# A change to a kernel

A Trainium2 kernel in Tile. Each change is traced through the code before it is run; then its result is given, and at the end why.

## The inputs

From the reference program:

~~~python
D_MODEL = 1024
BATCH = 1
SEQ = 512
DEPTH = 1
GRID_W = 64
DILATED_GROUPS = ((128, 1), (512, 4), (2048, 16))
N_GROUPS_A = len(DILATED_GROUPS)
HEADS_PER_GROUP_A = 8
HEAD_DIM_A = 64
N_HEADS_A = N_GROUPS_A * HEADS_PER_GROUP_A
GROUP_WIDTH_A = HEADS_PER_GROUP_A * HEAD_DIM_A
A_QKV_WIDTH = 3 * N_HEADS_A * HEAD_DIM_A
BAND_BLK = 64
N_HEADS_B = 8
N_KV_B = 2
GQA_GROUP_B = N_HEADS_B // N_KV_B
HEAD_DIM_B = 128
B_Q_WIDTH = N_HEADS_B * HEAD_DIM_B
B_KV_WIDTH = N_KV_B * HEAD_DIM_B
ROPE_THETA = 10000.0
Q_BLOCK = 128
N_BRANCHES = 2
GATE_WIDTH = N_BRANCHES * D_MODEL
IN_WIDTH = A_QKV_WIDTH + B_Q_WIDTH + 2 * B_KV_WIDTH + GATE_WIDTH
N_BUCKETS = 32
MAX_DISTANCE = 1024
D_FF = 2816
EPS = 1e-6
NEG_INF = -1e30
kernel_name = 'hybrid_dilated_axial_gqa_macaron'
_drawn_inputs = setup_inputs
def setup_inputs(seed: int = 0) -> dict:
    key = jax.random.key(seed)
    ks = jax.random.split(key, 24)
    f32 = jnp.float32
    def w(k, shape, fan_in):
        return jax.random.normal(k, shape, f32) * (fan_in ** -0.5)
    def gain(k, shape):
        return 1.0 + 0.05 * jax.random.normal(k, shape, f32)
    L, D = DEPTH, D_MODEL
    return {
        'x': jax.random.normal(ks[0], (BATCH, SEQ, D), f32),
        'ffn1_norm': gain(ks[1], (L, D)),
        'ffn1_w1': w(ks[2], (L, D, D_FF), D),
        'ffn1_w3': w(ks[3], (L, D, D_FF), D),
        'ffn1_w2': w(ks[4], (L, D_FF, D), D_FF),
        'mix_norm': gain(ks[5], (L, D)),
        'w_in': w(ks[6], (L, D, IN_WIDTH), D),
        'b_gate': 0.02 * jax.random.normal(ks[7], (L, GATE_WIDTH), f32),
        'q_norm': gain(ks[8], (L, HEAD_DIM_B)),
        'k_norm': gain(ks[9], (L, HEAD_DIM_B)),
        'rel_bias': 0.5 * jax.random.normal(ks[10], (N_BUCKETS, N_HEADS_A), f32),
        'w_branch_a': w(ks[11], (L, GROUP_WIDTH_A, D), GROUP_WIDTH_A),
        'w_branch_b': w(ks[12], (L, B_Q_WIDTH, D), B_Q_WIDTH),
        'w_out': w(ks[13], (L, D, D), D),
        'ffn2_norm': gain(ks[14], (L, D)),
        'ffn2_w1': w(ks[15], (L, D, D_FF), D),
        'ffn2_w3': w(ks[16], (L, D, D_FF), D),
        'ffn2_w2': w(ks[17], (L, D_FF, D), D_FF),
        'final_norm': gain(ks[18], (D,)),
    }
def setup_inputs(seed=0):
    import zlib
    import numpy as np
    out = dict(_drawn_inputs(seed))
    spreads = {}
    factors = {'mix_norm': 7.809, 'b_gate': 8.0, 'q_norm': 8.0, 'k_norm': 8.0, 'ffn2_norm': 2.898}
    for name, (base, spread) in spreads.items():
        noise = np.random.default_rng([zlib.crc32(name.encode()), seed]).standard_normal(out[name].shape)
        drawn = base * np.exp(spread * noise) if base else spread * noise
        out[name] = __import__('jax').numpy.asarray(drawn.astype(out[name].dtype))
    for name, factor in factors.items():
        out[name] = (out[name] * factor).astype(out[name].dtype)
    return out
~~~

## The kernel

This version passes the check below.

~~~python
import math
from contextlib import ExitStack
import numpy as np
import concourse.bass as bass
import concourse.bacc as bacc
import concourse.tile as tile
from concourse import mybir
from concourse.bass_utils import run_bass_kernel_spmd
F32 = mybir.dt.float32
F32R = mybir.dt.float32r
AF = mybir.ActivationFunctionType
ALU = mybir.AluOpType
PSUM = bass.MemoryType.PSUM
DRAM = bass.MemoryType.DRAM
AHEAD = 2
GAP_X = 23
GAP_V = 4
GAP_S = 2
GAP_B = 1
LAG = 1
T = 512
D = 1024
NK = 8
FF = 2816
NF = 22
EPS = 1e-6
GRID_W = 64
N_BUCKETS = 32
MAX_DISTANCE = 1024
NEG = -1e30
V0, V1, V2 = 383, 255, 255
NV = V0 + V1 + V2
HD_A = 64
HD_B = 128
G_FFN1, G_MIX, G_FFN2, G_FIN, G_BG = 0, 8, 16, 24, 32
GP = 896
NP = GP + 1024
def tile_at(li):
    if li < 4:
        return 256 * li, (256 if li < 3 else 128), (0 if li < 3 else 64)
    return GP + 256 * (li - 4), 256, 256
def f32(t):
    return t.bitcast(F32)
class Layer:
    def __init__(self, ctx, tc, a):
        self.tc, self.nc, self.a = tc, tc.nc, a
        ctx.enter_context(tc.manual_schedule(engines={mybir.EngineType.PE}))
        pool = lambda n, **k: ctx.enter_context(tc.tile_pool(name=n, **k))
        self.dram = pool("dram", bufs=1, space=DRAM)
        self.cst = pool("cst", bufs=1)
        self.wp = pool("wp", bufs=3)
        self.tmp = pool("tmp", bufs=4)
        self.psm = pool("psm", bufs=4, space=PSUM)
        self.psa = pool("psa", bufs=4, space=PSUM)
        nc = self.nc
        c = self.cst
        self.x = [c.tile([128, T], F32, name=f"x{d}") for d in range(NK)]
        self.par = c.tile([128, 48], F32, name="par")
        nc.scalar.dma_start(self.par, a["par"])
        self.ident = c.tile([128, 128], F32, name="ident")
        self.ones = c.tile([128, 1], F32, name="ones")
        nc.vector.memset(self.ones, 1.0)
        self.mhalf = c.tile([128, 4], F32, name="mhalf")
        nc.vector.memset(self.mhalf, -0.5)
        nc.scalar.activation(self.ones, self.ones, AF.Copy)
        self.r = c.tile([128, 8], F32, name="r")
        self.R = c.tile([128, T], F32, name="R")
        self.acc = c.tile([128, T], F32, name="acc")
        self.open_h()
        self.gate_d = self.dram.tile([16, 128, T], F32, name="gate_d")
        self.items = ([("v", g) for g in range(3)] + [("qk", h) for h in range(4)] + [("g", j) for j in range(6)]
                      + [("b", 0), ("g", 6), ("g", 7), ("b", 1), ("b", 2)] + [("g", j) for j in range(8, 16)])
        span = {"v": ("wav", 4), "qk": ("waq", 6), "g": ("wg", 1), "b": ("wb", 4)}
        self.order = [("w13a", i) for i in range(2 * NF)] + [("w2a", i) for i in range(NF)]
        for kind, n in self.items:
            name, m = span[kind]
            self.order += [(name, m * n + i) for i in range(m)]
        self.order += [("wab", i) for i in range(12)] + [("wo", i) for i in range(8)]
        self.order += [("w13b", i) for i in range(2 * NF)] + [("w2b", i) for i in range(NF)]
        self.ready, self.used = [], 0
    def open_h(self):
        self.hctx = ExitStack()
        hp = self.hctx.enter_context(self.tc.tile_pool(name="hp", bufs=1, side="right", reuse_waits="tile"))
        self.hH = [hp.tile([128, T], F32R, name=f"hH{d}") for d in range(NK)]
        self.hL = [hp.tile([128, T], F32R, name=f"hL{d}") for d in range(NK)]
    def split(self, dst_pool, src, shape, tagH, tagL):
        nc = self.nc
        H = dst_pool.tile(shape, F32R, tag=tagH, name=tagH)
        L = dst_pool.tile(shape, F32R, tag=tagL, name=tagL)
        nc.scalar.copy(H, src)
        nc.vector.tensor_sub(L, src, f32(H))
        return H, L
    def prefetch(self):
        name, n = self.order[len(self.ready)]
        raw = self.wp.tile([128, 1024], F32, tag="wr", name="wr")
        self.nc.sync.dma_start(raw, self.a[name][n])
        self.ready.append(self.split(self.wp, raw, [128, 1024], "wh", "wl"))
    def weights(self, name, n):
        assert self.order[self.used] == (name, n), (self.order[self.used], name, n)
        while len(self.ready) < min(len(self.order), self.used + 1 + AHEAD):
            self.prefetch()
        self.used += 1
        return self.ready[self.used - 1]
    def mm3(self, out, lH, lL, rH, rL, start, stop):
        mm = self.nc.tensor.matmul
        mm(out, lH, rH, start=start, stop=False)
        mm(out, lH, rL, start=False, stop=False)
        mm(out, lL, rH, start=False, stop=stop)
    def bank(self):
        return self.psm.tile([128, T], F32, tag="mm", name="mm")
    def aux(self, name):
        return self.psa.tile([128, T], F32, tag="aux", name=name)
    def feat(self, name, n, done):
        ps = self.bank()
        H, L = self.weights(name, n)
        for k in range(NK):
            s = slice(128 * k, 128 * k + 128)
            self.mm3(ps, H[:, s], L[:, s], self.hH[k], self.hL[k], k == 0, k == NK - 1)
            if k == NK - 1:
                done(ps)
            yield
    def pair(self, name, done):
        ws = [self.weights(name, c) for c in range(2)]
        banks = [self.bank() for _ in ws]
        for k in range(NK):
            s = slice(128 * k, 128 * k + 128)
            for c, (H, L) in enumerate(ws):
                self.mm3(banks[c], H[:, s], L[:, s], self.hH[k], self.hL[k], k == 0, k == NK - 1)
                if k == NK - 1:
                    done[c](banks[c])
                yield
    def token(self, name, n, toks, done):
        banks = [self.bank() for _ in toks]
        for c in range(4):
            H, L = self.weights(name, n + c)
            for j, (b, tok) in enumerate(zip(banks, toks)):
                for kk in range(2):
                    k = 2 * c + kk
                    s = slice(512 * kk, 512 * kk + 512)
                    self.mm3(b, tok(self.hH[k]), tok(self.hL[k]), H[:, s], L[:, s], k == 0, k == NK - 1)
                    if k == NK - 1:
                        done(j, b)
                    yield
    def block(self, name, n):
        if n % 8 == 0:
            self.cur = self.weights(name, n // 8)
        s = slice(128 * (n % 8), 128 * (n % 8) + 128)
        return self.cur[0][:, s], self.cur[1][:, s]
    def blocks(self, name, rows):
        n = 0
        for pairs, done in rows:
            ps = self.bank()
            for k, pair in enumerate(pairs):
                self.mm3(ps, *self.block(name, n), *pair, k == 0, k == len(pairs) - 1)
                n += 1
            done(ps)
    @staticmethod
    def weave(main, fill):
        for n in main:
            for _ in range(n):
                next(fill, None)
    def norm_h(self, d, g):
        nc = self.nc
        gc = self.par[:, g + d:g + d + 1]
        nc.scalar.activation(self.hH[d], self.x[d], AF.Copy, scale=gc)
        nc.vector.scalar_tensor_tensor(self.hL[d], self.x[d], gc, f32(self.hH[d]), op0=ALU.mult, op1=ALU.subtract)
    def norm_sq(self, d):
        nc = self.nc
        if d == 0:
            nc.scalar.activation(self.acc, self.x[d], AF.Square)
        else:
            sq = self.tmp.tile([128, T], F32, tag="sq", name="sq", bufs=2)
            nc.scalar.activation(sq, self.x[d], AF.Square)
            eng = nc.vector if d >= NK - 2 else nc.gpsimd
            eng.tensor_add(self.acc, self.acc, sq)
    def rpow(self, dst, src, inv):
        nc = self.nc
        n = dst.shape[-1]
        ms = self.tmp.tile([128, 4], F32, tag="ms", name="ms")[:, :n]
        nc.vector.tensor_scalar(ms, src, inv, EPS, op0=ALU.mult, op1=ALU.add)
        nc.gpsimd.tensor_tensor(dst, ms, self.mhalf[:, :n], op=ALU.pow)
    def stat_r(self, parts=None, tiles=range(4)):
        ps = self.aux("stat")
        todo = [(src, i) for src in parts or [self.acc[:, :]] for i in tiles]
        for n, (src, i) in enumerate(todo):
            c = 128 * (i - tiles[0]) if src.shape[-1] < T else 128 * i
            self.nc.tensor.matmul(ps[:, i:i + 1], src[:, c:c + 128], self.ones, start=n == 0, stop=n == len(todo) - 1)
        s = slice(tiles[0], tiles[-1] + 1)
        self.rpow(self.r[:, s], ps[:, s], 1.0 / D)
    def stat_R(self, tiles=range(4)):
        nc = self.nc
        pr = self.aux("rb")
        for i in tiles:
            nc.tensor.transpose(pr[:, 128 * i:128 * i + 128], self.r[:, i:i + 1].to_broadcast([128, 128]), self.ident)
        s = slice(128 * tiles[0], 128 * tiles[-1] + 128)
        nc.scalar.copy(self.R[:, s], pr[:, s])
    def stat_p(self):
        nc = self.nc
        nc.vector.tensor_copy(self.Rp.rearrange("p (r m) -> p r m", r=4), self.R.rearrange("p (m r) -> p r m", r=4))
        pr = self.aux("rps")
        for r in range(4):
            nc.tensor.transpose(pr[:, r:r + 1], self.Rp[0:1, 128 * r:128 * r + 128], self.ident[0:1, 0:1])
        nc.vector.tensor_copy(self.r[:, 4:8], pr[:, 0:4])
    def ffn(self, s, gnext, hooks, out=None):
        nc, tc = self.nc, self.tc
        with tc.tile_pool(name="g", bufs=1, reuse_waits="tile") as gp:
            g, t = [], {}
            def done1(ps):
                t[1] = self.tmp.tile([128, T], F32, tag="t", name="t1")
                nc.vector.tensor_mul(t[1], ps, self.R)
                nc.scalar.activation(t[1], t[1], AF.Silu)
            def done3(ps):
                t3 = self.tmp.tile([128, T], F32, tag="t", name="t3")
                nc.vector.tensor_mul(t3, ps, self.R)
                self.pin = nc.gpsimd.tensor_mul(t3, t[1], t3)
                g.append(self.split(gp, t3, [128, T], f"gH{len(g)}", f"gL{len(g)}"))
            held = []
            def later(fn):
                return lambda ps: fn(ps) if held is None else held.append((fn, ps))
            def up():
                if s == "a":
                    yield from self.pair("w13a", (later(done1), later(done3)))
                for f in range(s == "a", NF):
                    yield from self.feat("w13" + s, 2 * f, later(done1))
                    yield from self.feat("w13" + s, 2 * f + 1, later(done3))
            def down(d, ps):
                nc.vector.scalar_tensor_tensor(self.x[d], ps, 0.5, self.x[d], op0=ALU.mult, op1=ALU.add)
                if out is None:
                    self.norm_h(d, gnext)
                    self.norm_sq(d)
                    return
                self.norm_sq(d)
                nc.scalar.activation(self.x[d], self.x[d], AF.Copy, scale=self.par[:, gnext + d:gnext + d + 1])
            for n, _ in enumerate(up()):
                if n in hooks:
                    hooks[n]()
                    if hooks[n] == self.stat_R:
                        for fn, ps in held:
                            fn(ps)
                        held = None
            rows = [(g, lambda ps, d=d: down(d, ps)) for d in range(NK)]
            if out is None:
                self.blocks("w2" + s, rows)
                return
            self.blocks("w2" + s, rows[:-1])
            d = NK - 1
            ws = [self.block("w2" + s, d * NF + f) for f in range(NF)]
            halves = []
            def tail(hf):
                cs = slice(256 * hf, 256 * hf + 256)
                tiles = range(2 * hf, 2 * hf + 2)
                self.stat_r([self.acc[:, :], halves[hf]], tiles)
                yield
                self.stat_R(tiles)
                for e in range(NK):
                    y = self.x[e][:, cs]
                    (nc.gpsimd if e in (1, 4) else nc.vector).tensor_mul(y, y, self.R[:, cs])
                    (nc.scalar if hf and e % 2 else nc.sync).dma_start(out[e][:, cs], y)
                yield
            first = None
            for hf in range(2):
                cs = slice(256 * hf, 256 * hf + 256)
                ps = self.bank()
                for f in range(NF):
                    self.mm3(ps[:, 0:256], *ws[f], g[f][0][:, cs], g[f][1][:, cs], f == 0, f == NF - 1)
                    if hf and f in (4, 11):
                        next(first)
                xs = self.x[d][:, cs]
                nc.vector.scalar_tensor_tensor(xs, ps[:, 0:256], 0.5, xs, op0=ALU.mult, op1=ALU.add)
                sq = self.tmp.tile([128, 256], F32, tag="sqh", name="sqh", bufs=2)
                nc.scalar.activation(sq, xs, AF.Square)
                nc.scalar.activation(xs, xs, AF.Copy, scale=self.par[:, gnext + d:gnext + d + 1])
                halves.append(sq)
                first = first or tail(0)
            for _ in tail(1):
                pass
    def bias_load(self, bp):
        nc = self.nc
        self.bt = {}
        for k, shape in (("rel_bias", [32, 24]), ("onehot", [32, NV]), ("vmask", [8, NV])):
            self.bt[k] = bp.tile(shape, F32, name=k)
            nc.sync.dma_start(self.bt[k], self.a[k])
        self.bt["v"] = bp.tile([8, NV], F32, name="v")
        self.zd = self.dram.tile([8, 128, NV], F32, name="zd")
        self.vd = self.dram.tile([8, NV], F32, name="vd")
    def bias_rows(self):
        nc = self.nc
        v, o = self.bt["v"], 0
        for g, n in enumerate((V0, V1, V2)):
            ps = self.aux("bps")
            nc.tensor.matmul(ps[:8, :n], self.bt["rel_bias"][:, 8 * g:8 * g + 8], self.bt["onehot"][:, o:o + n], start=True, stop=True)
            nc.vector.scalar_tensor_tensor(v[:, o:o + n], ps[:8, :n], 8.0, self.bt["vmask"][:, o:o + n], op0=ALU.mult, op1=ALU.add)
            o += n
        nc.gpsimd.dma_start(self.vd, v)
    def bias_spread(self, h):
        src = self.vd[h]
        with self.tc.issue_after(self.pin.ins):
            self.nc.gpsimd.dma_start(self.zd[h], bass.AP(tensor=src.tensor, offset=src.offset, ap=[[0, 128], [1, NV]]))
    def stream(self):
        nc = self.nc
        for kind, n in self.items:
            if kind == "v":
                toks = [(lambda t, r=r: t[:, r:T:4]) if n else (lambda t, r=r: t[:, 128 * r:128 * r + 128]) for r in range(4)]
                def done(j, b, g=n):
                    rc = self.r[:, j + (4 if g else 0):j + (5 if g else 1)]
                    if j % 2:
                        nc.vector.tensor_scalar(self.V[g][:, j, :], b, rc, None, op0=ALU.mult)
                    else:
                        nc.scalar.activation(self.V[g][:, j, :], b, AF.Copy, scale=rc)
                yield from self.token("wav", 4 * n, toks, done)
            elif kind == "qk":
                qk = {}
                for j, (part, g) in enumerate([(0, 0), (1, 0), (0, 1), (1, 1), (0, 2), (1, 2)]):
                    def done(ps, part=part, g=g):
                        t = self.ap.tile([128, T], F32, tag="qk", name="qk", bufs=10)
                        if g == 0:
                            nc.vector.tensor_mul(t, ps, self.R)
                        else:
                            nc.vector.tensor_mul(t.rearrange("p (r m) -> p r m", r=4),
                                                 ps.rearrange("p (m r) -> p r m", r=4),
                                                 self.Rp.rearrange("p (r m) -> p r m", r=4))
                        qk[part, g] = t
                    yield from self.feat("waq", 6 * n + j, done)
                self.qk[n] = qk
            elif kind == "g":
                def done(ps, j=n):
                    z = self.tmp.tile([128, T], F32, tag="t", name="z")
                    nc.vector.tensor_mul(z, ps, self.R)
                    nc.sync.dma_start(self.gate_d[j], z)
                yield from self.feat("wg", n, done)
            else:
                toks = [(lambda t, i=i: t[:, 128 * i:128 * i + 128]) for i in range(4)]
                yield from self.token("wb", 4 * n, toks, lambda i, b, grp=n: self.rope(grp, i, b))
            self.past.add((kind, n))
    def until(self, fill, item):
        while item not in self.past:
            next(fill)
    def scores_a(self, hp, res):
        nc, ap, qk = self.nc, self.ap, self.qk[hp]
        W = []
        for h in range(2):
            w = ap.tile([128, T], F32, tag="W", name="W", bufs=3)
            src = self.zd[2 * hp + h]
            nc.sync.dma_start(w[:, 0:256], bass.AP(tensor=src.tensor, offset=src.offset + 127, ap=[[NV - 1, 128], [1, 256]]))
            nc.sync.dma_start(w[:, 256:512].rearrange("p (a c) -> p a c", a=2),
                              bass.AP(tensor=src.tensor, offset=src.offset + V0 + 127, ap=[[NV - 1, 128], [V1, 2], [1, 128]]))
            W.append(w)
        P = [ap.tile([128, NP], F32, tag="P", name="P", bufs=2) for _ in range(2)]
        MX = ap.tile([128, 8, 2], F32, tag="MX", name="MX", bufs=2)
        SO = ap.tile([128, 2, 8, 4], F32, tag="SO", name="SO", bufs=2)
        for pair in range(4):
            banks = [self.aux("S") for _ in range(2)]
            heads = []
            for h in range(2):
                hs, ps, mv = slice(64 * h, 64 * h + 64), banks[h], []
                for u in range(2):
                    li = 2 * pair + u
                    n, o = tile_at(li)[1], 256 * u
                    if li < 3:
                        mv.append((ps[:, o:o + n], qk[0, 0][hs, 64 + 128 * li:192 + 128 * li],
                                   qk[1, 0][hs, 128 * li:128 * li + 256]))
                    elif li == 3:
                        mv += [(ps[64 * e:64 * e + 64, o:o + 128], qk[0, 0][hs, 448 * e:448 * e + 64],
                                qk[1, 0][hs, 384 * e:384 * e + 128]) for e in range(2)]
                    else:
                        c = slice(128 * (li - 4), 128 * (li - 4) + 128)
                        mv += [(ps[:, o + 128 * (g - 1):o + 128 * g], qk[0, g][hs, c], qk[1, g][hs, c]) for g in (1, 2)]
                heads.append(mv)
            for both in zip(*heads):
                for args in both:
                    nc.tensor.matmul(*args, start=True, stop=True)
            for h in range(2):
                for u in range(2):
                    li = 2 * pair + u
                    off, n, w0 = tile_at(li)
                    nc.vector.tensor_tensor_reduce(P[h][:, off:off + n], banks[h][:, 256 * u:256 * u + n], W[h][:, w0:w0 + n],
                                                   HD_A ** -0.5, -3e38, op0=ALU.add, op1=ALU.max,
                                                   accum_out=MX[:, li, h:h + 1])
            yield GAP_S
        for h in range(2):
            nc.vector.tensor_scalar(SO[:, 0, :, h], MX[:, :, h], -1.0, None, op0=ALU.mult)
            for li in range(8):
                off, n, _ = tile_at(li)
                sl = P[h][:, off:off + n]
                nc.scalar.activation(sl, sl, AF.Exp, bias=SO[:, 0, li, h:h + 1], scale=1.0,
                                     accum_out=SO[:, 0, li, 2 + h:3 + h])
        d0 = self.dram.tile([T, 4], F32, name=f"d0_{hp}")
        d1 = self.dram.tile([T, 4], F32, name=f"d1_{hp}")
        nview = lambda d: d[64:448].rearrange("(i p) s -> p i s", p=128)
        pview = lambda d: d.rearrange("(p r) s -> p r s", r=4)
        q = nc.sync
        q.dma_start(nview(d0), SO[:, 0, 0:3, :])
        for e in range(2):
            q.dma_start(d0[448 * e:448 * e + 64], SO[64 * e:64 * e + 64, 0, 3, :])
        q.dma_start(pview(d1), SO[:, 0, 4:8, :])
        q.dma_start(SO[:, 1, 4:8, :], pview(d0))
        q.dma_start(SO[:, 1, 0:3, :], nview(d1))
        for e in range(2):
            q.dma_start(SO[64 * e:64 * e + 64, 1, 3, :], d1[448 * e:448 * e + 64])
        MN = ap.tile([128, 8, 2], F32, tag="MN", name="MN", bufs=2)
        nc.vector.tensor_tensor(MN, SO[:, 0, :, 0:2], SO[:, 1, :, 0:2], op=ALU.min)
        E = ap.tile([128, 2, 8, 2], F32, tag="E", name="E", bufs=2)
        for s in range(2):
            nc.vector.tensor_sub(E[:, s], MN, SO[:, s, :, 0:2])
        nc.scalar.activation(E, E, AF.Exp)
        L = ap.tile([128, 2, 8, 2], F32, tag="L", name="L", bufs=2)
        nc.vector.tensor_mul(L, E, SO[:, :, :, 2:4])
        nc.vector.tensor_add(MN, L[:, 0], L[:, 1])
        nc.vector.reciprocal(MN, MN)
        F = ap.tile([128, 8, 2], F32, tag="F", name="F", bufs=2)
        nc.vector.tensor_mul(F, E[:, 0], MN)
        res += [P, F]
        yield GAP_X
    def values_a(self, hp, P, F):
        nc, ap, V = self.nc, self.ap, self.V
        po = self.bank()
        pend = []
        def flush():
            for both in zip(*pend.pop(0)):
                for oc, v, p, st, sp in both:
                    nc.tensor.matmul(oc, v, p, start=st, stop=sp)
        def scale(stage):
            for h in range(2):
                for li in (2 * stage, 2 * stage + 1):
                    off, n, _ = tile_at(li)
                    sl = P[h][:, off:off + n]
                    nc.vector.tensor_scalar(sl, sl, F[:, li, h:h + 1], None, op0=ALU.mult)
        scale(0)
        for stage in range(4):
            nb = 3 if stage == 1 else 4
            c0 = 512 * stage if stage < 2 else GP + 512 * (stage - 2)
            heads = []
            for h in range(2):
                ps = self.aux("T")
                pt = ap.tile([128, T], F32, tag="PT", name="PT", bufs=4)
                for b in range(nb):
                    nc.tensor.transpose(ps[:, 128 * b:128 * b + 128], P[h][:, c0 + 128 * b:c0 + 128 * b + 128], self.ident)
                cp = nc.scalar.copy if h else nc.vector.tensor_copy
                cp(pt[:, :128 * nb], ps[:, :128 * nb])
                fs = slice(128 * hp + 64 * h, 128 * hp + 64 * h + 64)
                out = po[64 * h:64 * h + 64]
                vt = lambda g, j: V[g][:, j, fs]
                pc = lambda b, n=128, o=0: pt[:, 128 * b + o:128 * b + o + n]
                qn = lambda i: out[:, 64 + 128 * i:192 + 128 * i]
                if stage == 0:
                    mv = [(qn(0), vt(0, 0), pc(0)), (qn(0), vt(0, 1), pc(1)), (qn(1), vt(0, 1), pc(2)), (qn(1), vt(0, 2), pc(3))]
                elif stage == 1:
                    mv = [(qn(2), vt(0, 2), pc(0)), (qn(2), vt(0, 3), pc(1)), (out[:, 0:64], vt(0, 0), pc(2, 64)),
                          (out[:, 448:512], vt(0, 3), pc(2, 64, 64))]
                else:
                    r0 = 2 * (stage - 2)
                    mv = [(out[:, r0 + u // 2:T:4], vt(1 + u % 2, r0 + u // 2), pc(u)) for u in range(4)]
                heads.append([(*m, stage == 0 and n == 0, stage == 3 and n == 3) for n, m in enumerate(mv)])
            pend.append(heads)
            if len(pend) > 1:
                flush()
            if stage < 3:
                scale(stage + 1)
            yield GAP_V
        flush()
        nc.scalar.copy(self.oH[hp], po)
        nc.vector.tensor_sub(self.oL[hp], po, f32(self.oH[hp]))
    def rope_tables(self, bp):
        nc, a = self.nc, self.a
        cs = bp.tile([128, 4, 2, 64], F32, name="cs")
        nc.sync.dma_start(cs, a["cs"])
        gq = bp.tile([128, 2, 2, 64], F32, name="gq")
        nc.sync.dma_start(gq, a["gqk"])
        self.tabs = []
        for w in range(2):
            GC = bp.tile([128, 4, 2, 64], F32, name=f"GC{w}")
            GS = bp.tile([128, 4, 2, 64], F32, name=f"GS{w}")
            for i in range(4):
                for half in range(2):
                    for dst, e in ((GC, 0), (GS, 1)):
                        nc.vector.scalar_tensor_tensor(dst[:, i, half], gq[:, w, half], 1.0 if w else HD_B ** -0.5, cs[:, i, e],
                                                       op0=ALU.mult, op1=ALU.mult)
            self.tabs.append((GC, GS))
        self.bp = bp
        self.roped = {}
    def rope(self, grp, i, b):
        nc, bp = self.nc, self.bp
        nh = 2 if grp == 0 else 4
        GC, GS = self.tabs[1 if grp == 0 else 0]
        rc = self.r[:, i:i + 1]
        w = 128 * nh
        xk = bp.tile([128, T], F32, tag="xk", name="xk", bufs=4)
        nc.scalar.activation(xk[:, :w], b[:, :w], AF.Copy, scale=rc)
        if grp == 0:
            nc.scalar.activation(self.vH[:, i, :], b[:, 256:512], AF.Copy, scale=rc)
            nc.vector.scalar_tensor_tensor(self.vL[:, i, :], b[:, 256:512], rc, f32(self.vH)[:, i, :], op0=ALU.mult, op1=ALU.subtract)
        sq = self.tmp.tile([128, T], F32, tag="sq", name="sqb", bufs=2)
        nc.scalar.activation(sq[:, :w], xk[:, :w], AF.Square)
        ss = self.tmp.tile([128, 4], F32, tag="ss", name="ss")
        nc.vector.tensor_reduce(ss[:, :nh], sq[:, :w].rearrange("p (h d) -> p h d", d=128), axis=mybir.AxisListType.X, op=ALU.add)
        rs = self.tmp.tile([128, 4], F32, tag="rs", name="rs")
        self.rpow(rs[:, :nh], ss[:, :nh], 1.0 / HD_B)
        x4 = xk[:, :w].rearrange("p (h e d) -> p h e d", h=nh, e=2)
        bc = lambda t: t[:, i].unsqueeze(1).to_broadcast([128, nh, 2, 64])
        xa = bp.tile([128, 4, 2, 64], F32, tag="xa", name="xa", bufs=2)[:, :nh]
        xb = bp.tile([128, 4, 2, 64], F32, tag="xb", name="xb", bufs=2)[:, :nh]
        nc.vector.tensor_mul(x4, x4, rs[:, :nh].unsqueeze(2).unsqueeze(3).to_broadcast([128, nh, 2, 64]))
        nc.vector.tensor_mul(xa, x4, bc(GC))
        nc.gpsimd.tensor_mul(xb, x4, bc(GS))
        nc.vector.tensor_sub(x4[:, :, 0], xa[:, :, 0], xb[:, :, 1])
        nc.vector.tensor_add(x4[:, :, 1], xb[:, :, 0], xa[:, :, 1])
        self.roped[grp, i] = xk
    def rope_t(self, grp, first, gap):
        nc = self.nc
        nh = 2 if grp == 0 else 4
        dH = self.kH if grp == 0 else self.qH[:, 4 * (grp - 1):4 * grp]
        dL = self.kL if grp == 0 else self.qL[:, 4 * (grp - 1):4 * grp]
        for i in range(4):
            yield gap if i else first
            xk = self.roped.pop((grp, i))
            w = 128 * nh
            pt = self.aux("Tq")
            for h in range(nh):
                nc.tensor.transpose(pt[:, 128 * h:128 * h + 128], xk[:, 128 * h:128 * h + 128], self.ident)
            pv = pt[:, :w].rearrange("p (h t) -> p h t", t=128)
            s = slice(128 * i, 128 * i + 128)
            nc.scalar.copy(dH[:, :, s], pv)
            nc.vector.tensor_sub(dL[:, :, s], pv, f32(dH)[:, :, s])
    def attn_b(self, pp):
        nc = self.nc
        qH, qL, kH, kL, vH, vL = self.qH, self.qL, self.kH, self.kL, self.vH, self.vL
        P, po, pend = {}, {}, []
        def score(h, i):
            ps = self.aux("Sb")
            s = slice(128 * i, 128 * i + 128)
            self.mm3(ps, qH[:, h, s], qL[:, h, s], kH[:, h // 4, :], kL[:, h // 4, :], True, True)
            nm = pp.tile([128, 1], F32, tag="nm", name="nm", bufs=4)
            nc.vector.tensor_reduce(nm, ps, axis=mybir.AxisListType.X, op=ALU.max, negate=True)
            p = pp.tile([128, T], F32, tag="P", name="Pb", bufs=8 + LAG)
            lq = pp.tile([128, 1], F32, tag="lq", name="lq", bufs=4)
            nc.scalar.activation(p, ps, AF.Exp, bias=nm, scale=1.0, accum_out=lq)
            nc.vector.reciprocal(lq, lq)
            nc.vector.tensor_scalar(p, p, lq, None, op0=ALU.mult)
            P[h, i] = p
        def flip(h, k):
            pt = self.aux("Tb")
            for j in range(4):
                nc.tensor.transpose(pt[:, 128 * j:128 * j + 128], P[h, j][:, 128 * k:128 * k + 128], self.ident)
            H, L = self.split(pp, pt, [128, T], "PTH", "PTL")
            fs = slice(128 * (h // 4), 128 * (h // 4) + 128)
            pend.append((h, k, vH[:, k, fs], vL[:, k, fs], H, L, k == 0, k == 3))
        def value():
            h, k, *args = pend.pop(0)
            if k == 0:
                po[h] = self.bank()
            self.mm3(po[h], *args)
            if k == 3:
                nc.scalar.copy(qH[:, h, :], po[h])
                nc.vector.tensor_sub(qL[:, h, :], po[h], f32(qH)[:, h, :])
        for s in range(37 + LAG):
            if s < 32:
                score(s // 4, s % 4)
            t = s - 4 - LAG
            if 0 <= t < 32:
                flip(t // 4, t % 4)
            if pend and t > 0:
                value()
            yield GAP_B
        assert not pend
    def mixer(self):
        nc, tc = self.nc, self.tc
        self.past, self.qk = set(), {}
        fill = self.stream()
        with tc.tile_pool(name="oA", bufs=1, reuse_waits="tile") as oa:
            self.oH = [oa.tile([128, T], F32R, name=f"oH{h}") for h in range(4)]
            self.oL = [oa.tile([128, T], F32R, name=f"oL{h}") for h in range(4)]
            with tc.tile_pool(name="A", bufs=1, reuse_waits="tile") as ap:
                self.ap = ap
                self.Rp = ap.tile([128, T], F32, name="Rp")
                self.V = [ap.tile([128, 4, 512], F32, name=f"V{g}") for g in range(3)]
                for n, fn in ((7, self.stat_r), (5, self.stat_R), (5, self.stat_p)):
                    for _ in range(n):
                        next(fill)
                    fn()
                for hp in range(4):
                    self.until(fill, ("qk", hp))
                    res = []
                    self.weave(self.scores_a(hp, res), fill)
                    self.weave(self.values_a(hp, *res), fill)
            self.until(fill, ("g", 5))
            with tc.tile_pool(name="B", bufs=1, reuse_waits="tile") as bp:
                self.qH = bp.tile([128, 8, T], F32R, name="qH")
                self.qL = bp.tile([128, 8, T], F32R, name="qL")
                with tc.tile_pool(name="KV", bufs=1, reuse_waits="tile") as kv:
                    self.kH = kv.tile([128, 2, T], F32R, name="kH")
                    self.kL = kv.tile([128, 2, T], F32R, name="kL")
                    self.vH = kv.tile([128, 4, 256], F32R, name="vH")
                    self.vL = kv.tile([128, 4, 256], F32R, name="vL")
                    with tc.tile_pool(name="Bp", bufs=1, reuse_waits="tile") as b2:
                        self.rope_tables(b2)
                        self.until(fill, ("b", 0))
                        self.weave(self.rope_t(0, 4, 4), fill)
                        self.until(fill, ("b", 1))
                        self.weave(self.rope_t(1, 6, 6), fill)
                        self.until(fill, ("b", 2))
                        self.weave(self.rope_t(2, 6, 6), fill)
                    with tc.tile_pool(name="Ba", bufs=2, reuse_waits="tile") as pp:
                        self.weave(self.attn_b(pp), fill)
                for _ in fill:
                    pass
                self.hctx.close()
                with tc.tile_pool(name="M", bufs=1, reuse_waits="tile") as mp:
                    mH = [mp.tile([128, T], F32R, name=f"mH{d}") for d in range(NK)]
                    mL = [mp.tile([128, T], F32R, name=f"mL{d}") for d in range(NK)]
                    m = {}
                    def gate(j):
                        z = mp.tile([128, T], F32, tag="z", name="zg", bufs=4)
                        nc.sync.dma_start(z, self.gate_d[j])
                        nc.scalar.activation(z, z, AF.Sigmoid, bias=self.par[:, G_BG + j:G_BG + j + 1])
                        return z
                    def done_a(d, ps):
                        m[d] = mp.tile([128, T], F32, tag="ma", name="ma", bufs=2)
                        nc.vector.tensor_mul(m[d], ps, gate(d))
                    def done_b(d, ps):
                        z = gate(NK + d)
                        nc.vector.tensor_mul(z, ps, z)
                        nc.vector.tensor_add(z, z, m[d])
                        nc.scalar.copy(mH[d], z)
                        nc.vector.tensor_sub(mL[d], z, f32(mH[d]))
                    def done_o(d, ps):
                        nc.vector.tensor_add(self.x[d], self.x[d], ps)
                        self.norm_h(d, G_FFN2)
                        self.norm_sq(d)
                    oa_p = list(zip(self.oH, self.oL))
                    ob_p = [(self.qH[:, k, :], self.qL[:, k, :]) for k in range(8)]
                    rows = []
                    for d in range(NK):
                        rows += [(oa_p, lambda ps, d=d: done_a(d, ps)), (ob_p, lambda ps, d=d: done_b(d, ps))]
                    self.blocks("wab", rows)
                    self.open_h()
                    mm = list(zip(mH, mL))
                    self.blocks("wo", [(mm, lambda ps, d=d: done_o(d, ps)) for d in range(NK)])
    def layer(self, out):
        nc, tc = self.nc, self.tc
        raws = [self.wp.tile([128, 1024], F32, tag="wr", name="wr") for _ in range(2)]
        self.ready = [tuple(self.wp.tile([128, 1024], F32R, tag=t, name=t) for t in ("wh", "wl")) for _ in range(2)]
        for d in range(NK):
            nc.sync.dma_start(self.x[d], self.a["x"][d])
            if d % 2 == 0:
                s = slice(128 * d, 128 * d + 256)
                for c in range(2):
                    nc.sync.dma_start(raws[c][:, s], self.a["w13a"][c][:, s])
            self.norm_h(d, G_FFN1)
            if d % 2 == 0:
                for raw, (H, L) in zip(raws, self.ready):
                    nc.scalar.copy(H[:, s], raw[:, s])
                    nc.vector.tensor_sub(L[:, s], raw[:, s], f32(H)[:, s])
        nc.sync.dma_start(self.ident, self.a["ident"])
        def squares():
            for d in range(NK):
                self.norm_sq(d)
        with tc.tile_pool(name="bt", bufs=1, side="right") as bp:
            hooks = {8: squares, 22: self.stat_r, 26: self.stat_R, 40: lambda: self.bias_load(bp), 60: self.bias_rows}
            for h in range(8):
                hooks[80 + 16 * h] = lambda h=h: self.bias_spread(h)
            self.ffn("a", G_MIX, hooks)
        self.mixer()
        self.ffn("b", G_FIN, {7: self.stat_r, 12: self.stat_R}, out)
        self.hctx.close()
def t5_bucket(rel):
    n = N_BUCKETS // 2
    e = n // 2
    ab = np.abs(rel)
    af = np.maximum(ab, 1).astype(np.float32)
    large = e + (np.log(af / e) / math.log(MAX_DISTANCE / e) * (n - e)).astype(np.int32)
    large = np.minimum(large, n - 1)
    return np.where(rel > 0, n, 0) + np.where(ab < e, ab, large)
def constants():
    d0 = np.arange(V0) - 191
    d1 = np.arange(V1) - 127
    d2 = np.arange(V2) - 127
    rel = np.concatenate([d0, 4 * d1, 4 * d2])
    ok = np.concatenate([np.abs(d0) <= 64, np.abs(d1) <= 64, d2 % 4 == 0])
    onehot = (np.arange(N_BUCKETS)[:, None] == t5_bucket(rel)[None, :]).astype(np.float32)
    vmask = np.broadcast_to(np.where(ok, 0.0, 8.0 * NEG).astype(np.float32), (8, NV))
    t = np.arange(T)
    freq = (10000.0 ** (-np.arange(32) / 32)).astype(np.float32)
    ang = np.concatenate([(t // GRID_W).astype(np.float32)[:, None] * freq,
                          (t % GRID_W).astype(np.float32)[:, None] * freq], axis=-1).astype(np.float64)
    cs = np.stack([np.cos(ang), np.sin(ang)], axis=1).astype(np.float32)
    cs = cs.reshape(4, 128, 2, 64).transpose(1, 0, 2, 3)
    return {"onehot": onehot, "vmask": vmask, "cs": cs, "ident": np.eye(128, dtype=np.float32)}
def feat_chunks(w):
    k, n = w.shape
    return w.reshape(k // 128, 128, n // 128, 128).transpose(2, 1, 0, 3).reshape(n // 128, 128, k)
def block_chunks(w):
    k, n = w.shape
    b = w.reshape(k // 128, 128, n // 128, 128).transpose(2, 0, 1, 3).reshape(-1, 8, 128, 128)
    return b.transpose(0, 2, 1, 3).reshape(-1, 128, 1024)
def token_chunks(w):
    k, n = w.shape
    return w.reshape(4, 2, 128, n // 512, 512).transpose(3, 0, 2, 1, 4).reshape(-1, 128, 1024)
def arrange(inp):
    p = {k: np.asarray(v) for k, v in inp.items()}
    out = constants()
    out["x"] = p["x"][0].T.reshape(NK, 128, T)
    col = lambda v: v.reshape(-1, 128).T
    par = np.concatenate([col(p["ffn1_norm"][0]), col(p["mix_norm"][0]), col(p["ffn2_norm"][0]),
                          col(p["final_norm"]), col(p["b_gate"][0])], axis=1)
    out["par"] = par
    out["rel_bias"] = p["rel_bias"]
    half = np.concatenate([np.arange(0, 128, 2), np.arange(1, 128, 2)])
    gqk = np.stack([p["q_norm"][0][half], p["k_norm"][0][half]]).reshape(1, 2, 2, 64)
    out["gqk"] = np.broadcast_to(gqk, (128, 2, 2, 64))
    for s, n in (("a", 1), ("b", 2)):
        w1 = feat_chunks(p[f"ffn{n}_w1"][0])
        w3 = feat_chunks(p[f"ffn{n}_w3"][0])
        out["w13" + s] = np.stack([w1, w3], axis=1).reshape(2 * NF, 128, 1024)
        out["w2" + s] = block_chunks(p[f"ffn{n}_w2"][0])
    w = p["w_in"][0]
    wa = w[:, :4608].reshape(D, 3, 3, 512)
    qk = wa[:, 0:2].reshape(D, 2, 3, 4, 128).transpose(0, 3, 2, 1, 4).reshape(D, 24 * 128)
    out["waq"] = feat_chunks(qk)
    out["wav"] = token_chunks(wa[:, 2].reshape(D, 1536))
    wq = w[:, 4608:5632].reshape(D, 8, 128)[:, :, half].reshape(D, 1024)
    wk = w[:, 5632:5888].reshape(D, 2, 128)[:, :, half].reshape(D, 256)
    out["wb"] = token_chunks(np.concatenate([wk, w[:, 5888:6144], wq], axis=1))
    out["wg"] = feat_chunks(w[:, 6144:])
    out["wab"] = block_chunks(np.concatenate([p["w_branch_a"][0], p["w_branch_b"][0]], axis=0))
    out["wo"] = block_chunks(p["w_out"][0])
    return {k: np.ascontiguousarray(v) for k, v in out.items()}
def emit(tc, aps, out):
    with ExitStack() as ctx:
        Layer(ctx, tc, aps).layer(out)
def kernel(**inputs):
    arrays = arrange(inputs)
    nc = bacc.Bacc("TRN2", target_bir_lowering=False, num_devices=1)
    aps = {k: nc.dram_tensor(f"in_{k}", v.shape, mybir.dt.from_np(v.dtype), kind="ExternalInput").ap()
           for k, v in arrays.items()}
    out = nc.dram_tensor("out_y", (NK, 128, T), F32, kind="ExternalOutput").ap()
    with tile.TileContext(nc) as tc:
        emit(tc, aps, out)
    res = run_bass_kernel_spmd(nc, [{f"in_{k}": v for k, v in arrays.items()}], core_ids=[0])
    y = np.asarray(res.results[0]["out_y"]).reshape(D, T).T
    return np.ascontiguousarray(y)[None]
~~~

## The check

Each version is built for the chip and then run in the instruction-level simulator with its race detector on. The run must end, and the outputs must be finite and agree with the reference within bounds. A version can fail by a data race, a semaphore race, a deadlock, NaN or inf, wrong values, a read of memory that it has not written, or a refusal by the build. The simulator fills memory that was never written with NaN and refuses most reads of bytes that still belong to an earlier tile. Tile gives a tile its slot at its first write; tiles of one tag take their slots in the order in which the code first writes them, while other ready work may be reordered; a deadlock over slots is found when the kernel is built. The race detector takes semaphore waits and drains, with what follows from them, as order. Queue order serves between TensorE's matmuls and transposes, except in the row-tile case below; on another engine it does not order a compute instruction's write after an earlier compute instruction's read, whatever the distance. It also counts as data races, when nothing orders them, two engines on one PSUM bank and 32-partition quadrant, reads included; two matmuls from different row tiles of one tiling mode into one bank and quadrant; and two Pool instructions in which different Q7 cores both read or both write the same 16 partitions, the cores being counted from each operand's start partition. A wait on an engine's compute instruction covers its earlier compute instructions. Most reads of SBUF or PSUM bytes last written under another tensor's name are refused, padding included.

## Change 1, to the kernel above

~~~diff
--- before.py
+++ after.py
@@ -13,7 +13,7 @@
 PSUM = bass.MemoryType.PSUM
 DRAM = bass.MemoryType.DRAM
 AHEAD = 2
-GAP_X = 23
+GAP_X = 8
 GAP_V = 4
 GAP_S = 2
 GAP_B = 1
@@ -312,7 +312,7 @@
                 qk = {}
                 for j, (part, g) in enumerate([(0, 0), (1, 0), (0, 1), (1, 1), (0, 2), (1, 2)]):
                     def done(ps, part=part, g=g):
-                        t = self.ap.tile([128, T], F32, tag="qk", name="qk", bufs=10)
+                        t = self.ap.tile([128, T], F32, tag="qk", name="qk", bufs=9)
                         if g == 0:
                             nc.vector.tensor_mul(t, ps, self.R)
                         else:
@@ -339,13 +339,13 @@
         nc, ap, qk = self.nc, self.ap, self.qk[hp]
         W = []
         for h in range(2):
-            w = ap.tile([128, T], F32, tag="W", name="W", bufs=3)
+            w = ap.tile([128, T], F32, tag="W", name="W", bufs=2)
             src = self.zd[2 * hp + h]
             nc.sync.dma_start(w[:, 0:256], bass.AP(tensor=src.tensor, offset=src.offset + 127, ap=[[NV - 1, 128], [1, 256]]))
             nc.sync.dma_start(w[:, 256:512].rearrange("p (a c) -> p a c", a=2),
                               bass.AP(tensor=src.tensor, offset=src.offset + V0 + 127, ap=[[NV - 1, 128], [V1, 2], [1, 128]]))
             W.append(w)
-        P = [ap.tile([128, NP], F32, tag="P", name="P", bufs=2) for _ in range(2)]
+        P = [ap.tile([128, NP], F32, tag="P", name="P", bufs=4) for _ in range(2)]
         MX = ap.tile([128, 8, 2], F32, tag="MX", name="MX", bufs=2)
         SO = ap.tile([128, 2, 8, 4], F32, tag="SO", name="SO", bufs=2)
         for pair in range(4):
@@ -410,7 +410,6 @@
         F = ap.tile([128, 8, 2], F32, tag="F", name="F", bufs=2)
         nc.vector.tensor_mul(F, E[:, 0], MN)
         res += [P, F]
-        yield GAP_X
     def values_a(self, hp, P, F):
         nc, ap, V = self.nc, self.ap, self.V
         po = self.bank()
@@ -577,11 +576,17 @@
                     for _ in range(n):
                         next(fill)
                     fn()
+                held = None
                 for hp in range(4):
                     self.until(fill, ("qk", hp))
                     res = []
                     self.weave(self.scores_a(hp, res), fill)
-                    self.weave(self.values_a(hp, *res), fill)
+                    if held:
+                        self.weave(self.values_a(hp - 1, *held), fill)
+                    held = res
+                for _ in range(GAP_X):
+                    next(fill)
+                self.weave(self.values_a(3, *held), fill)
             self.until(fill, ("g", 5))
             with tc.tile_pool(name="B", bufs=1, reuse_waits="tile") as bp:
                 self.qH = bp.tile([128, 8, T], F32R, name="qH")
~~~

### Trace

1. The diff in order.
   - `GAP_X` goes from 23 to 8.
   - Tag `qk` goes from 10 to 9 slots of 2048 B.
   - Tag `W` goes from 3 to 2 slots of 2048 B.
   - Tag `P` goes from 2 to 4 slots of `NP`*4 = 7680 B.
   - `scores_a` loses its last `yield GAP_X`.
   - In `mixer`, `values_a(hp - 1)` now runs after `scores_a(hp)`, and after the loop come 8 fills and `values_a(3)`.

   No operand, shape or engine inside an instruction changes.

2. Is `scores_a` still a generator that fills `res`? `yield GAP_S` remains in the pair loop. `weave` exhausts the generator, so the code after the last yield runs up to `res += [P, F]`. At hp 0 `held` is None and `values_a` is skipped. At hp 1, `values_a(0, P0, F0)` runs; at hp 3, `values_a(2)`; after the loop, `held` holds hp 3. Each head pair gets one call with its own P and F, and `oH[hp]`, `oL[hp]` are written for 0..3. Closed by `held = res` standing after the call.

3. Can nine `qk` slots be too few? Each hp writes six tiles, one at the eighth yield of each feature.
   - `until(("qk", 0))` ends one yield into qk 1. `scores_a(0)` gives 4*2 = 8 fills, reaching yield 9 of qk 1, so one qk 1 tile is written. Live: 6 + 1 = 7 of 9.
   - `until(("qk", 1))` then writes the other five, tiles 8..12. Tile 10 takes the slot of tile 1, whose last reader is a score matmul of hp 0, already issued earlier on the hand-ordered PE.
   - hp 1: the scores reach yield 9 of qk 2 (tile 13, over tile 4 of hp 0). `values_a(0)` adds 16 fills to yield 25, giving tiles 14 and 15; their slots were those of tiles 5 and 6, read only by hp 0's scores. At `until(("qk", 2))`, tiles 16..18 replace tiles 7..9, read by `scores_a(1)`, which is already emitted.
   - hp 3 has no further qk tiles after it.

   Every slot wanted is freed by earlier code.

4. Does the removed third `W` slot close a cycle? Both W tiles of hp are read by `tensor_tensor_reduce` in `scores_a(hp)`. The next pair's DMAs come in `scores_a(hp+1)`, after all eight reduces per head. Those reduces depend on PE score matmuls, earlier `qk` tiles and P slots, none of which depends on the later W. Tile places the wait of the load on the reduces. The cost is latency only.

5. P lifetimes. P0 fills slots 0,1 and P1 fills slots 2,3 while P0 awaits `values_a(0)`. P2 wants slots 0,1; their last users are the `scale` writes and PE transposes of `values_a(0)`, emitted before `scores_a(2)`. P3 likewise follows `values_a(1)`. With only two slots, the reduces of hp 1 would wait on transposes standing later in PE order; `bufs=4` is what prevents that.

6. The small tiles have two slots. F0 is read in `values_a(0)`, after F1 is written and before F2: two live at once, two slots. F2 is first written after F0's last reader in code. MX, SO, MN, E and L are read only inside their own `scores_a`, the last reader of E being the `tensor_mul` into F. PT, with four slots, is used only in `values_a`. These close.

7. PSUM. `psm` has four banks and `psa` four. Scores take two aux banks per pair, emptied by VectorE; values take two per stage, emptied by ScalarE and VectorE. The stream in this stretch uses only `mm` banks. `po` has its first write at the flush in stage 1, and the fills beside it are `feat` items with one bank each, emptied by `done`. The exception needs a count of fills.

8. Fill count at the end. `until(("qk", 3))` ends on yield 1 of ("g", 0). Then come 8 (scores 3), 16 (values 2), 8 (`GAP_X`) and 16 (values 3), reaching yield 49. Six g items have 48 yields, so the last fill enters ("b", 0): `token` names four banks and issues one matmul group into `banks[0]`, before the last `flush()`. Does this lock the four slots against `po`? Slots go at first write: `po` holds one, `banks[0]` another, and the other b 0 banks are first written only by later fills. `flush()` follows with no new bank, then the copies to `oH[3]` and `oL[3]` release `po`. The remaining three banks come from slots of finished g items and `po`. No cycle.

9. Does that early b 0 step need `rope_tables`? `done` for b calls `self.rope` only at `k == NK - 1`, that is, in chunk c = 3; yield 1 is c = 0, j = 0. It touches `hH`, `hL` and `wp`, not pool A, so closing A is unaffected. `until(("g", 5))` finds the item already in `past`, since the add happens in the same `next`. `assert self.order[...]` holds because the stream's order is untouched.

10. Space in pool A's phase, in bytes per partition, with tiles padded to 32 B.
   - `cst`: 16384 + 192 + 512 + 96 + 4096 = 21280.
   - `hp`: 32768. `wp`: 9*4096 = 36864.
   - `tmp`: sq 4096, t 8192, sqh 2048, ms, ss, rs 384: 14720.
   - `oA`: 16384.
   - A: Rp 2048, V 24576, qk 18432, W 4096, P 30720, small tiles 1408, PT 8192: 89472.

   The sum is 211488. The Trainium skill's SBUF page leaves about 208 KiB on trn2 after the descriptor scratch. The margin is about 1,300 B. Either of the two cut slots, put back, would overflow (213536), so the cuts make the fit. A further fixed reservation above about 1,300 B is not shown by the printed lines. The other phases are unchanged; `bt` (right side) closed before the mixer.

11. Hazards from the new neighbours. PE now runs hp+1's scores ahead of hp's transposes; they write different tiles, and aux rotation waits on each evacuation. Within one score step, the two heads' matmuls start at partitions 0 and 64 but write separate banks, as `banks[h]` shows. `V`, read in `values_a`, is written by the v items, which precede qk 0 in `items`. The DRAM tensors `d0_{hp}` and `d1_{hp}` stay separate per hp. Values are the same arithmetic in another order across head pairs.

12. Weighing. No certain fault appears. The riskiest places are the margin of about 1,300 B, closed by the byte sum, and the P reuse across three head pairs, closed by `bufs=4` together with `values_a(hp - 1)` standing before the next `scores_a`. The forecast is a pass, with a refusal for space as the leading alternative.

Verdict before the run: it passes the check (chance of passing: 87 in 100).

### Result

The version passed the check. It also gave the right result on a Trainium2 chip.

## Why change 1 passed

A near version deadlocked:

~~~text
DeadlockException: Deadlock detected!
Tile wh_4810 (needed by I-4812, InstTensorCopy from kernel.py::90) is waiting for a slot of tag 'wh' (without tag= or offset=, a tile's tag is its name) of pool 'wp' (bufs=3); all of that tag's slots are held by wh_4640, wh_4677, wh_4730.
Tile mm_4696 (needed by I-4749, InstMatmult from kernel.py::420) is waiting for a slot of tag 'mm' (without tag= or offset=, a tile's tag is its name) of pool 'psm' (bufs=4); all of that tag's slots are held by mm_4671, mm_4672, mm_4673, mm_4674.
[cut]
~~~

From that version to this one:

~~~diff
--- before.py
+++ after.py
@@ -14,5 +14,5 @@
 DRAM = bass.MemoryType.DRAM
 AHEAD = 2
-GAP_X = 28
+GAP_X = 8
 GAP_V = 4
 GAP_S = 2
~~~

The weakest point is the four-bank `mm` tag while `values_a(3)` runs. Tile gives `po` its slot at its first write, the `flush()` in stage 1. Each of the four banks of `token("wb", 0, ...)` is released only after chunk c = 3. PE is hand-ordered by `manual_schedule`.

At hp 3, `until` leaves `fill` at yield 1 of ("g", 0). The scores add 8 and `values_a(2)` adds 16, giving 25. With `GAP_X = 8` it stands at 33. Stage 0 adds 4, so `po` gets its slot at 37, inside the 48 g yields. The fills end at 49: one bank of ("b", 0) is written before the last `flush()`, and the copies to `oH[3]` and `oL[3]` then release `po`.

With `GAP_X = 28` the count is 53 before `values_a(3)` and 57 after stage 0. The fourth b bank is first written at 55, so all four slots are taken before `po` is written. The message agrees: `mm_4696`, needed by matmul I-4749, waits on `mm_4671` to `mm_4674`; that these are `po` and the four b banks is likely. Their remaining matmuls stand behind it on PE. The `wh_4810` wait is likely a consequence.

The rule comes from the stated slot behaviour and the code. In the kernel before the change, the gap inside each `scores_a` ended `values_a(3)` at yield 48.

The trace in hindsight. The forecast was right. Step 8 decided it, with step 7's placement of the first write of `po`: the count to yield 49 shows one ("b", 0) bank written before the last `flush()`.

Recounted: the `qk` tiles 7 to 18, the 49 fills, and the space sum of 211488 B with about 1,300 B to spare.

Step 12 ranks the space margin and the P reuse as riskiest, while the near version broke at the place step 8 closed.

The build settles the open doubt over a further SBUF reservation for this size, and the chip run gave the right result. No second fault was named.

To carry over. When a change moves filler work around a hand-ordered PE sequence, count the filler to the first write of each long-lived PSUM tile and to its release, and check that a multi-bank filler item cannot hold or await all the tag's slots in between.
